# A change to a kernel

A Trainium2 kernel in Tile. Each change is traced through the code before it is run; then its result is given, and at the end why.

## The inputs

From the reference program:

~~~python
D_MODEL = 1024
BATCH = 1
SEQ = 256
DEPTH = 1
N_META = 16
DN_HEADS = 4
DN_HEAD_DIM = 128
DN_WIDTH = DN_HEADS * DN_HEAD_DIM
DN_CONV = 4
DN_CHUNK = 64
SB_HEADS = 8
SB_HEAD_DIM = 64
SB_WIDTH = SB_HEADS * SB_HEAD_DIM
SB_BLOCK = 128
N_BRANCH = 2
IN_COLS = 4 * DN_WIDTH + 2 * DN_HEADS + 3 * SB_WIDTH + N_BRANCH * D_MODEL
SPLIT_POINTS = [3 * DN_WIDTH, 4 * DN_WIDTH, 4 * DN_WIDTH + DN_HEADS, 4 * DN_WIDTH + 2 * DN_HEADS,
                4 * DN_WIDTH + 2 * DN_HEADS + 3 * SB_WIDTH]
COL_DN_V0 = 2 * DN_WIDTH
COL_SB_V0 = 4 * DN_WIDTH + 2 * DN_HEADS + 2 * SB_WIDTH
N_GROUPS = 4
EXPERTS_PER_GROUP = 8
TOP_K_IN_GROUP = 2
EXPERT_FF = 256
DEEPNORM_ALPHA = (2.0 * DEPTH) ** 0.25
DEEPNORM_BETA = (8.0 * DEPTH) ** -0.25
LN_EPS = 1e-5
RMS_EPS = 1e-6
DEPTH_2 = 2
N_MIXERS = 3
N_HEADS = 8
HEAD_DIM = D_MODEL // N_HEADS
ROT_DIM = HEAD_DIM // 4
ROPE_THETA = 500000.0
MOBA_BLOCK = 256
MOBA_TOPK = 3
Q_CHUNK = 16
POOL_WINDOWS = (2, 4, 8, 16)
CONV_WIDTH = 3
def setup_inputs(seed=0):
    out = dict(first_inputs(seed))
    for name, value in second_inputs(seed + 1).items():
        if name != "x":
            out[name + "_2"] = value
    return out
def setup_inputs(seed=0):
    import zlib
    import numpy as np
    out = dict(_drawn_inputs(seed))
    spreads = {}
    factors = {'b_gate': 8.0,
     'dn_norm_g': 7.009,
     'router_group_b': 8.0,
     'router_expert_b': 8.0,
     'norm_mix_2': 4.647,
     'norm_final_2': 22.976,
     'norm_mlp_2': 7.479,
     'pool_scale_2': 8.0}
    for name, (base, spread) in spreads.items():
        noise = np.random.default_rng([zlib.crc32(name.encode()), seed]).standard_normal(out[name].shape)
        drawn = base * np.exp(spread * noise) if base else spread * noise
        out[name] = __import__('jax').numpy.asarray(drawn.astype(out[name].dtype))
    for name, factor in factors.items():
        out[name] = (out[name] * factor).astype(out[name].dtype)
    return out
~~~

## The kernel

This version passes the check below. Parts that the changes do not touch are left out, as marked.

~~~python
from contextlib import ExitStack, nullcontext
import numpy as np
import concourse.bass as bass
import concourse.tile as tile
from concourse import mybir
from concourse.bass import ds
from concourse._compat import with_exitstack
F32 = mybir.dt.float32
F32R = mybir.dt.float32r
I32 = mybir.dt.int32
AF = mybir.ActivationFunctionType
OP = mybir.AluOpType
AX = mybir.AxisListType
PSUM = bass.MemoryType.PSUM
D = 1024
SEQ = 256
# ... lines 17 to 21 left out
CAP = 32
# ... lines 23 to 36 left out
N_LAST1 = 2
N_LAST2 = 4
# ... lines 39 to 52 left out
def _consts():
# ... lines 54 to 56 left out
    parts = {}
    parts["ident"] = np.eye(128)
    parts["ones"] = np.ones((128, 128))
    parts["strict"] = np.where(i > j, 1.0, 0.0)
    tri = np.where(i <= j, 0.0, NEG)
    parts["iota"] = np.broadcast_to(np.arange(32.0) - 1000.0, (128, 32))
    parts["rev4"] = np.broadcast_to(4.0 - np.arange(4.0), (128, 4))
    parts["eid"] = np.broadcast_to(np.concatenate([np.arange(32) // 4, np.arange(32) % 4]).astype(float), (128, 64))
    fr = np.float32(500000.0) ** (-np.arange(0, 32, 2, dtype=np.float32) / np.float32(32.0))
    parts["freq"] = np.broadcast_to(fr[None].astype(np.float32), (128, 16))
    parts["nincl"] = np.where(i >= j, 0.0, NEG)
    for s in (1, 2, 4, 8, 16, 32, 64):
        same = (i // (2 * s)) == (j // (2 * s))
        parts[f"lev{s}"] = np.where(same & ((i // s) % 2 == 1) & ((j // s) % 2 == 0), 1.0, 0.0)
    blk = (i // 32 == j // 32) & (i % 32 < 16) & (j % 32 < 16)
    parts["nincl_m"] = np.where(blk & (i >= j), 0.0, NEG)
    parts["strict_m"] = np.where(blk & (i > j), 1.0, 0.0)
# ... lines 74 to 78 left out
    parts["sbmask"] = sb
# ... lines 80 to 83 left out
    parts["zmask"] = zm
# ... lines 85 to 87 left out
    parts["sel3"] = s3
    parts["hmask"] = (np.arange(4)[None, :] == j // 32).astype(float)
    parts["causal"] = np.concatenate([tri, np.zeros((128, 128)), tri], axis=1)
    off, o = {}, 0
    for n, a in parts.items():
        off[n] = (o, a.shape[1])
        o += a.shape[1]
    arr = np.concatenate([np.asarray(a, np.float32) for a in parts.values()], axis=1)
# ... lines 96 to 123 left out
STILL = [False] * 24 + [True] * 8 + [u for u in UP for _ in range(2)] + [True] * 2 + [u for u in UP for _ in range(2)]
# ... lines 125 to 143 left out
def host_arrays(inp):
# ... lines 145 to 176 left out
    parts = {"dn": wst(w_in[:, 0:1536]),
# ... lines 178 to 183 left out
    pre = np.stack([parts[n][i] for n, i in PRE_ORDER])
# ... lines 185 to 200 left out
    def mlp(up, down):
        u = pair(wst(up), 2).reshape(8, 2, 128, 2048)
        d = down.reshape(8, 2, 2, 128, 1024).transpose(0, 1, 3, 2, 4).reshape(8, 2, 128, 2048)
        o = [u[0]]
        for g in range(8):
            o += [u[g + 1], d[g]] if g < 7 else [d[g]]
        return np.concatenate(o, axis=0)
# ... lines 208 to 210 left out
    post = [qkv, pair(wst(f["attn_w_o_2"][0]), 2), mlp(f["mlp_w_up_2"][0], f["mlp_w_down_2"][0]),
            pw, mlp(f["mlp_w_up_2"][1], f["mlp_w_down_2"][1])]
    a["wpost"] = np.ascontiguousarray(np.concatenate(post, axis=0))
    return a
@with_exitstack
def tile_hybrid_block(ctx: ExitStack, tc: tile.TileContext, A, out, dump=None, stop=99):
    nc = tc.nc
    V, S, G, PE = nc.vector, nc.scalar, nc.gpsimd, nc.tensor
    dump = dump or (lambda *a: None)
    perm = ctx.enter_context(tc.tile_pool(name="perm", bufs=1))
    small = ctx.enter_context(tc.tile_pool(name="small", bufs=2))
    ring = ctx.enter_context(tc.tile_pool(name="ring", bufs=N_RING))
    cvt = ctx.enter_context(tc.tile_pool(name="cvt", bufs=2))
    early = ctx.enter_context(tc.tile_pool(name="early", bufs=1))
    cvp = [cvt]
    act1 = ctx.enter_context(tc.tile_pool(name="act1", bufs=1))
    cst = perm.tile([128, _NPERM], F32, name="cst")
    colv = perm.tile([128, _NV], F32, name="colv")
    wrt = perm.tile([128, 288], F32, name="wrt")
    rcb = perm.tile([128, 2, 36], F32, name="rcb")
    perm.tile([128, PAD], F32, name="pad")
    def C(n, p=slice(0, 128)):
        o, w = _COFF[n]
        return cst[p, o:o + w] if o < _NPERM else cpre[p, o - _NPERM:o - _NPERM + w]
    def col(n, i):
        o, _ = _VCOLS[n]
        return colv[:, o + i:o + i + 1]
    def row(n, pool, tag="row"):
        o, w = _ROWS[n]
        t = pool if tag is None else pool.tile([128, w], F32, tag=tag, name="row_" + n)
        src = A["rowv"]
        nc.sync.dma_start(t, bass.AP(tensor=src.tensor, offset=src.offset + o, ap=[[0, 128], [1, w]]))
        return t
    def load_chunk(dram, i, pool=None):
        t = (pool or ring).tile([128, 2048], F32, tag="w", name="wraw")
        nc.sync.dma_start(t, dram[i])
        return t
    def split_into(hi, lo, src, sub=None, after=(None, None)):
        with tc.issue_after(after[0].ins) if after[0] else nullcontext():
            S.copy(hi, src)
        with tc.issue_after(after[1].ins) if after[1] else nullcontext():
            (sub or V).tensor_tensor(lo, src, hi.bitcast(F32), op=OP.subtract)
    class Stream:
        def __init__(self, dram, n_chunks, g_halves=(), extra={}, still=()):
            self.g_halves, self.extra, self.depth, self.still = g_halves, extra, 2, still
            self.after = (None, None)
            self.dram, self.i, self.n, self.raw, self.q, self.got = dram, 0, n_chunks, [], [], 0
        def load(self, n):
            while self.got < min(n, self.n):
                self.raw.append(load_chunk(self.dram, self.got))
                self.got += 1
        def split(self):
            i, q = divmod(self.i, 2)
            self.i += 1
            if q == 0:
                self.load(i + N_RING)
                self.cur = self.raw.pop(0)
            s = slice(q * 1024, q * 1024 + 1024)
            pool, tag = self.extra.get(self.i - 1) or (cvp[self.i // 2 % len(cvp)], "cv")
            if self.still:
                o = SHIFT if self.still[self.i - 1] else 0
                w = pool.tile([128, 2048 + 64], F32R, tag=tag, name="wsplit")
                wh, wl = w[:, o:o + 1024], w[:, o + 1024:o + 2048]
            else:
                w = pool.tile([128, 2048], F32R, tag=tag, name="wsplit")
                wh, wl = w[:, :1024], w[:, 1024:]
            split_into(wh, wl, self.cur[:, s], G if self.i - 1 in self.g_halves else V, self.after)
            self.q.append((wh, wl))
        def ahead(self):
            while self.i < 2 * self.n and len(self.q) < self.depth:
                self.split()
        def half(self):
            self.ahead()
            return self.q.pop(0)
    def ws_half(stream, m0, nk, xh, xl, width, fn, newbank):
        wh, wl = stream.half()
        for q in range(8 // nk):
            p = newbank()
            for k in range(nk):
                o = (q * nk + k) * 128
                PE.matmul(p[:, :width], wh[:, o:o + 128], xh[:, k, :], start=k == 0, stop=False)
# ... lines 292 to 297 stand in the diff
        for k in range(8):
            o = slice(k * 128, k * 128 + 128)
            for (wh, wl), p in zip(ws, ps_):
                PE.matmul(p[:, :width], wh[:, o], xh[:, k, :], start=k == 0, stop=False)
                PE.matmul(p[:, :width], wl[:, o], xh[:, k, :], start=False, stop=False)
        for m, (wh, wl), p in zip(ms, ws, ps_):
            for k in range(8):
                o = slice(k * 128, k * 128 + 128)
                PE.matmul(p[:, :width], wh[:, o], xl[:, k, :], start=False, stop=k == 7)
            fn(m, p)
    def xs_half(stream, k0, nk, xh, xl, banks, t0=0):
        wh, wl = stream.half()
        for k in (k0, k0 + 1):
            w1 = wh[:, (k - k0) * 512:(k - k0 + 1) * 512]
            w2 = wl[:, (k - k0) * 512:(k - k0 + 1) * 512]
            for c in range(2):
                tsl = slice(t0 + c * 128, t0 + c * 128 + 128)
                PE.matmul(banks[c], xh[:, k, tsl], w1, start=k == 0, stop=False)
                PE.matmul(banks[c], xh[:, k, tsl], w2, start=False, stop=False)
                PE.matmul(banks[c], xl[:, k, tsl], w1, start=False, stop=k == nk - 1)
    def xs_front(stream, n, nk, xh, xl, banks):
        ws = [stream.half() for _ in range(n)]
        for part in range(2):
            for i, k in [(k // 2, k) for k in range(2 * n)]:
                w = ws[i][part][:, k % 2 * 512:k % 2 * 512 + 512]
                for x_ in (xh,) if part else (xh, xl):
                    for c in range(2):
                        PE.matmul(banks[c], x_[:, k, c * 128:c * 128 + 128], w, start=k == 0 and not part and x_ is xh,
                                  stop=part == 1 and k == nk - 1)
    RS_A, RS_C = 2.38924456, 0.703952253
    RS_Q = (-3.0 / 8.0 * RS_C ** 5, 10.0 / 8.0 * RS_C ** 3, -15.0 / 8.0 * RS_C)
    def rsqrt(x, shape):
        P, n = shape
        y = small.tile([128, 12], F32, tag="rs_y", name="rs_y")[:P, :n]
        z = small.tile([128, 12], F32, tag="rs_z", name="rs_z")[:P, :n]
        t = small.tile([128, 12], F32, tag="rs_t", name="rs_t")[:P, :n]
        ti = small.tile([128, 12], I32, tag="rs_i", name="rs_i")[:P, :n]
        V.tensor_scalar(ti, x.bitcast(I32), 1, None, op0=OP.arith_shift_right)
        V.tensor_scalar(y.bitcast(I32), ti, -1.0, float(0x5F1FFFF9), op0=OP.mult, op1=OP.add)
        V.tensor_tensor(t, y, y, op=OP.mult)
        V.tensor_tensor(t, t, x, op=OP.mult)
        V.scalar_tensor_tensor(z, t, -RS_A, y, op0=OP.add, op1=OP.mult)
        V.tensor_tensor(t, z, z, op=OP.mult)
        V.tensor_tensor(t, t, x, op=OP.mult)
        V.tensor_scalar(y, t, RS_Q[0], RS_Q[1], op0=OP.mult, op1=OP.add)
        V.tensor_tensor(y, y, t, op=OP.mult)
        V.scalar_tensor_tensor(y, y, RS_Q[2], z, op0=OP.add, op1=OP.mult)
        return y
    def rsqrt1(x):
        P = x.shape[0]
        ti = small.tile([128, 1], I32, tag="r1_i", name="r1_i", bufs=4)[:P]
        y, z, t = [small.tile([128, 1], F32, tag=f"r1_{k}", name="r1", bufs=4)[:P] for k in "yzt"]
        V.tensor_scalar(ti, x.bitcast(I32), 1, None, op0=OP.arith_shift_right)
        V.tensor_scalar(y.bitcast(I32), ti, -1.0, float(0x5F1FFFF9), op0=OP.mult, op1=OP.add)
        V.scalar_tensor_tensor(t, y, x, y, op0=OP.mult, op1=OP.mult)
        V.scalar_tensor_tensor(z, t, -RS_A, y, op0=OP.add, op1=OP.mult)
        V.scalar_tensor_tensor(t, z, x, z, op0=OP.mult, op1=OP.mult)
        V.tensor_scalar(y, t, RS_Q[0], RS_Q[1], op0=OP.mult, op1=OP.add)
        V.tensor_tensor(y, y, t, op=OP.mult)
        V.scalar_tensor_tensor(y, y, RS_Q[2], z, op0=OP.add, op1=OP.mult)
        return y
    def moments(mv, s):
        s = s if isinstance(s, list) else [s[:, 0:512], s[:, 512:1024]]
        P = s[0].shape[0]
        st = small.tile([128, 2, 6], F32, tag="bnst", name="bnst", bufs=4)
        for q in range(2):
            V.bn_stats(st[:P, q, :], s[q])
        V.bn_aggr(mv[:P], st[:P].rearrange("p a b -> p (a b)"))
        return P
    def ln_stats(s, eps=1e-5):
        mv = small.tile([128, 2], F32, tag="mv", name="mv", bufs=4)
        P = moments(mv, s)
        V.tensor_scalar(mv[:P, 1:2], mv[:P, 1:2], eps, None, op0=OP.add)
        return mv[:P, 0:1], rsqrt1(mv[:P, 1:2])
    def rescale(dst, src, mu, r, by_s):
        if not by_s:
            return V.tensor_scalar(dst, src, mu, r, op0=OP.subtract, op1=OP.mult)
        else:
            nm = small.tile([128, 1], F32, tag="nm", name="nm")[:dst.shape[0]]
            V.scalar_tensor_tensor(nm, mu, -1.0, r, op0=OP.mult, op1=OP.mult)
            return S.activation(dst, src, AF.Identity, bias=nm, scale=r)
    v3 = lambda t: t.rearrange("p (h d) -> p h d", d=128)
    HS = [slice(h * 128, (h + 1) * 128) for h in range(4)]
# ... lines 381 to 421 left out
    rows = (h0[:, 0, :], h0[:, 1, :], m_sb)
    mv3 = small.tile([128, 3, 2], F32, tag="mv3", name="mv3", bufs=1)
    G.memset(mv3, 1.0)
    for i, src in enumerate(rows):
# ... lines 426 to 429 left out
    for i, src in enumerate(rows):
        n = src.shape[0]
        front = rescale(src, src, mv3[:n, i, 0:1], r3[:n, i:i + 1], i == 1)
    wpre.after = (None, front)
    wpre.split()
    wpre.after = (None, None)
# ... lines 436 to 482 left out
        V.scalar_tensor_tensor(cv(m), cv(m), 1.0, ac, op0=OP.add, op1=OP.mult)
    st = mix.tile([128, T], F32, name="st")
    hs = mix.tile([128, 3, T], F32, name="hs")
    q32 = slice(32, 36)
    CH = ((0, 16), (16, 144), (144, 272))
    def ab_columns():
# ... lines 489 to 495 left out
        S.copy(hs[0:4, 0, :], p[0:4, :T])
# ... lines 497 to 503 left out
    def invert(At, n, levels, nm):
# ... lines 505 to 516 left out
        S.copy(X, p[:, :W])
        for s in levels:
            last = s == levels[-1]
# ... lines 520 to 526 left out
            S.copy(U, pu[:, :W])
# ... lines 528 to 531 left out
            if not last:
# ... lines 533 to 545 left out
    def delta():
# ... lines 547 to 568 left out
        for i, (a, b) in enumerate(CH):
# ... lines 570 to 573 left out
            for h in range(4):
                S.activation(junk(b - a), p[:b - a, HS[h]], AF.Square, accum_out=ssk[:b - a, i * 4 + h:i * 4 + h + 1])
# ... lines 576 to 578 left out
        for i, (a, b) in enumerate(CH):
# ... lines 580 to 587 left out
            S.copy(kT[:, :, a:b], v3(p)[:, :, :n])
        yield
        for c in range(2):
# ... lines 591 to 594 left out
            S.copy(t[:, :128], p[:, :128])
# ... lines 596 to 598 left out
        for q in (0, 32, 96):
            qs = slice(q, q + 4)
# ... lines 601 to 657 left out
        for h in range(4):
            sq = mix.tile([128, T], F32, tag="cacc", name="sq", bufs=3)
            S.activation(sq, cq[:, h, :], AF.Square)
# ... lines 661 to 669 left out
        for c in range(2):
# ... lines 671 to 674 left out
            S.copy(vr[c], v3(p))
# ... lines 676 to 678 left out
        S.copy(mrow, p[:, :256].rearrange("p (a d) -> p a d", d=128))
# ... lines 680 to 699 left out
        S.copy(Sst, p)
        oraw = mix.tile([128, 2, 512], F32, tag="cvv", name="oraw")
        yield
        for c in range(2):
# ... lines 704 to 739 left out
            for h in range(4):
                S.activation(junk(128), oraw[:, c, HS[h]], AF.Square, accum_out=ss[:, h:h + 1])
# ... lines 742 to 752 left out
    def stick(j, sb):
# ... lines 754 to 758 left out
        hps = [slice(0, 64), slice(64, 128)]
# ... lines 760 to 762 left out
        S.copy(vrow[:16, 0, :], p[:16, 0:128])
        S.copy(vrow[:, 1:3, :], p[:, 128:384].rearrange("p (a d) -> p a d", d=128))
# ... lines 765 to 767 left out
        S.activation(e, e, AF.Exp, scale=-1.0)
        S.activation(e, e, AF.Ln, bias=1.0)
        yield
        V.scalar_tensor_tensor(e, zs, 0.0, e, op0=OP.max, op1=OP.add)
# ... lines 772 to 780 left out
        for h in range(2):
# ... lines 782 to 786 left out
            S.copy(wt[:, h, :], pt[:, 0:384])
# ... lines 788 to 798 left out
    def gate(m):
        ws_half(wpre, m, 8, hh[:, :, META:], hl[:, :, META:], SEQ,
# ... lines 801 to 803 left out
    def fill():
        sb = None
        pz2 = [None, None]
        for kind, m in FILL:
            if kind == "sb":
# ... lines 809 to 811 left out
                ws_half(wpre, m, 8, hh[:, :, o:], hl[:, :, o:], T - o, lambda m_, p: S.copy(sb[:, m_ % 3, o:], p[:, :T - o]),
# ... lines 813 to 871 left out
    for n, m in enumerate(DN_ORDER):
        if n >= FRONT:
            ws_half(wpre, m, 8, hh, hl, T, dn_evac, bank)
# ... lines 875 to 900 left out
    for c in range(2):
# ... lines 902 to 906 left out
        for i in range(BS_AT[c], BS_AT[c + 1]):
            ws_half(wpre, 2 * i, 4, osh, osl, SEQ, sb_evac, bank)
# ... lines 909 to 914 left out
    for i in range(BS_AT[2], 4):
        ws_half(wpre, 2 * i, 4, osh, osl, SEQ, sb_evac, bank)
# ... lines 917 to 925 left out
    for i in range(4):
        ws_half(wpre, 2 * i, 4, odh, odl, SEQ, dn_merge, bank)
# ... lines 928 to 933 left out
    def mixed(c):
        for n in range(2):
            sl = (slice(None), c, slice(n * 512, n * 512 + 512))
            V.scalar_tensor_tensor(h0[sl], h0[sl], ALPHA, pw[n][c], op0=OP.mult, op1=OP.add)
    px.close()
    bank2 = bank4 = bank
    def accs():
        return [[bank("acc") for _ in range(2)] for _ in range(2)]
    evac_i = [0]
    def evac(dst, src):
        evac_i[0] += 1
        if evac_i[0] % 2:
            S.copy(dst, src)
# ... lines 947 to 959 left out
    for c in range(2):
        mixed(c)
        for kq in range(2):
# ... lines 963 to 965 left out
            S.copy(hT[:, c, kq * 4:kq * 4 + 4, :], v3(p))
# ... lines 967 to 978 left out
        V.tensor_tensor(o, a, b, op=op)
# ... lines 980 to 987 left out
    V.tensor_reduce(gm2, goh, axis=AX.X, op=OP.max)
# ... lines 989 to 1020 left out
    V.tensor_reduce(gs, ge_, axis=AX.X, op=OP.add)
# ... lines 1022 to 1043 left out
        V.tensor_scalar(nb, cnt, float(CAP), None, op0=OP.is_gt)
        for m_ in range(2, SEQ // CAP):
            V.scalar_tensor_tensor(nb, cnt, float(CAP * m_), nb, op0=OP.is_gt, op1=OP.add)
        V.tensor_tensor_scan(ci, nb, nb, 0.0, op0=OP.add, op1=OP.bypass)
# ... lines 1048 to 1051 left out
    def gather(g, Gt):
        xt = moe.tile([128, 8, 128], F32, tag="xt", name="xt")
        def part(k0, k1):
            p = bank2()
# ... lines 1056 to 1094 left out
        V.tensor_tensor(a1, a1, kf, op=OP.add)
# ... lines 1096 to 1105 left out
        V.tensor_scalar(act, cx, ctr, None, op0=OP.is_le)
        V.scalar_tensor_tensor(act, ci, ctr, act, op0=OP.is_gt, op1=OP.mult)
        off = rt([32], "xoff", tag="xoff")
        V.tensor_scalar(off, cx, ctr, float(CAP), op0=OP.subtract, op1=OP.mult)
# ... lines 1110 to 1125 left out
    def spare_tokens(act, off):
# ... lines 1127 to 1137 left out
        px_ = bank2()
# ... lines 1139 to 1142 left out
        xx = rt([8, CAP], "xx")
        V.tensor_tensor(xx, px_[:, :8 * CAP].rearrange("p (k s) -> p k s", s=CAP),
                        colv[:, lg:lg + 8, None].to_broadcast([128, 8, CAP]), op=OP.mult)
        V.tensor_tensor(xx, xx, colv[:, lb:lb + 8, None].to_broadcast([128, 8, CAP]), op=OP.add)
        pp = bank2()
# ... lines 1148 to 1151 left out
        return xx, pm
    def spare_block(xx, pm, weights, loop=False):
        pg = bank2()
        for k in range(8):
            if k % 2 == 0:
                w = weights(k // 2)
            PE.matmul(pg[:CAP, :], xx[:, k, :], w[:, (k % 2) * 512:(k % 2 + 1) * 512], start=k == 0, stop=k == 7)
# ... lines 1159 to 1161 left out
        pt = bank2()
# ... lines 1163 to 1165 left out
        S.copy(hT.rearrange("p q s -> p (q s)"), pt[:, :2 * CAP])
        for n in range(2):
            ys = moe.tile([128, 512], F32, tag="xt" if loop else "ys" + "hl"[n], name="xys")[:CAP]
            w = weights(4 + n)
            py = bank2()
            for q in range(2):
                PE.matmul(py[:CAP, :], hT[:, q, :], w[:, q * 512:(q + 1) * 512], start=q == 0, stop=q == 1)
            S.copy(ys, py[:CAP, :])
            for c in range(2):
                PE.matmul(ya[c][n], pm[:, c * 128:(c + 1) * 128], ys, start=False, stop=False)
        V.tensor_scalar(ctr, ctr, 1.0, None, op0=OP.add)
    def overflow(wx):
        act, off, whoi = who_is_next()
        eg, ej = where(whoi)
        xx, pm = spare_tokens(act, off)
# ... lines 1181 to 1184 left out
        spare_block(xx, pm, weights, True)
    first, place = [], []
# ... lines 1187 to 1192 left out
    def places_of(Gc):
        pP = bank2()
# ... lines 1195 to 1218 left out
    def down(py, sl, hT, w, i, c0=0):
# ... lines 1220 to 1226 left out
    for g in range(NG):
# ... lines 1228 to 1236 left out
        pg = bank2()
# ... lines 1238 to 1255 left out
                    for c in range(2):
                        for n in range(2):
                            PE.matmul(ya[c][n], ident, res[:, c, n * 512:(n + 1) * 512], start=False, stop=False)
            if k == 5:
                Pm, Pw = places_of(Gt)
                if g + 1 < NG:
                    Gt = one_hot(g + 1)
        hid = moe.tile([128, 256], F32, tag="hid", name="hid")
        S.activation(hid, pg[:, :256], AF.Silu)
        V.tensor_tensor(hid, hid, pg[:, 256:], op=OP.mult)
        if g + 1 < NG:
            xt, part = gather(g + 1, Gt)
            part(0, 4)
            part(4, 8)
        pt = bank2()
        for i in range(2):
            PE.transpose(pt[:, i * 128:(i + 1) * 128], hid[:, i * 128:(i + 1) * 128], ident)
        hT = moe.tile([128, 2, 128], F32, tag="hT", name="hT")
        evac(hT, pt[:, :256].rearrange("p (q s) -> p q s", s=128))
        full, hf = slice(0, 512), (slice(0, 256), slice(256, 512))
        py = bank2()
        for i in range(2):
            down(py, full, hT, chunk(), i)
            prefetch(n_slots)
        pend.append((g, 0, Pm, weighted([(full, py)], Pw)))
        if g < NG - 1:
            py = bank2()
            for i in range(2):
                down(py, full, hT, chunk(), i)
                prefetch(n_slots)
            flush()
            pend.append((g, 1, Pm, weighted([(full, py)], Pw)))
        else:
            warm(WARM2)
            wx = slot()
            with tc.issue_after(last_load[0].ins):
                n_x = nc.values_load(n_ext[0:1, 0:1], min_val=0, max_val=14)
            with tc.For_i(0, n_x, 1):
                overflow(wx)
            py = [bank2()[:, :256], bank2()[:, :256]]
            for i in range(2):
                w = chunk()
                for q in range(2):
                    down(py[q], hf[q], hT, w, i)
            flush()
            pend.append((g, 1, Pm, weighted(list(zip(hf, py)), Pw)))
            flush()
        if g == NG - 2:
            res = slot().rearrange("p (c d) -> p c d", d=D)
            for o, op in ((lg, OP.mult), (lb, OP.add)):
                for q in range(2):
                    p = bank2()
                    for k in range(4):
                        PE.matmul(p[:, HS[k]], colv[:, o + 4 * q + k:o + 4 * q + k + 1].to_broadcast([128, 128]), ident,
                                  start=True, stop=True)
                    for c in range(2):
                        hs_ = slice(q * 512, (q + 1) * 512)
                        V.scalar_tensor_tensor(res[:, c, hs_], p, ALPHA, (h0 if op == OP.mult else res)[:, c, hs_],
                                               op0=OP.mult, op1=op)
    with tc.issue_after(added[0].ins):
        warm(WARM3)
    mv2 = small.tile([128, 2, 2], F32, tag="mv2", name="mv2", bufs=1)
    for c in range(2):
        moments(mv2[:, c, :], ya[c])
    V.tensor_scalar(mv2[:, :, 1], mv2[:, :, 1], 1e-5, None, op0=OP.add)
    r2 = rsqrt(mv2[:, :, 1], (128, 2))
    nm = small.tile([128, 1], F32, tag="nm", name="nm")
    V.scalar_tensor_tensor(nm, mv2[:, 0, 0:1], -1.0, r2[:, 0:1], op0=OP.mult, op1=OP.mult)
    for n in range(2):
        ns = slice(n * 512, n * 512 + 512)
        S.activation(h0[:, 0, ns], ya[0][n], AF.Identity, bias=nm, scale=r2[:, 0:1])
        rows2 = V.tensor_scalar(h0[:, 1, ns], ya[1][n], mv2[:, 1, 0:1], r2[:, 1:2], op0=OP.subtract, op1=OP.mult)
    mx.close()
    r2x.close()
    post = ctx.enter_context(tc.tile_pool(name="post", bufs=1, reuse_waits="tile"))
    cvp.append(ctx.enter_context(tc.tile_pool(name="cvt2", bufs=2, reuse_waits="tile")))
    wpost = Stream(A["wpost"], 81, still=STILL)
    wpost.load(N_RING)
    def scaled(x, k, gname, xh, xl):
        S.activation(xh[:, k, :], x[:, k, :], AF.Copy, scale=col(gname, k))
# ... lines 1336 to 1344 stand in the diff
                     h0[:, c, k * 128:(k + 1) * 128], ident)
    pk = [pk[k // 2][:, (k % 2) * 256:(k % 2 + 1) * 256] for k in range(8)]
    for k in range(8):
        x3 = S.activation(xh[:, k, :], pk[k], AF.Identity, bias=gb2[:, 1, k:k + 1], scale=gb2[:, 0, k:k + 1])
        affine(k + 1, x[:, k, :], pk[k], col("ln2g", k), col("ln2b", k))
        low = V.scalar_tensor_tensor(xl[:, k, :], x[:, k, :], col("nmix0", k), xh[:, k, :].bitcast(F32),
                                     op0=OP.mult, op1=OP.subtract)
        if k % 2:
            wpost.after = (mark["ACT"] if k < 4 else high, low)
            wpost.split()
        if k == 3:
            high = x3
    wpost.after = (None, None)
    dump("h2", x)
    if stop <= 2:
        return
    def mean_square(x, m, acc):
        sq = post.tile([128, 2, SEQ], F32, tag="sq", name="sq", bufs=2)
        S.activation(sq, x[:, m - 1:m + 1, :], AF.Square)
        if not acc:
            acc.append(sq)
        elif m < 7:
            t = post.tile([128, 2, SEQ], F32, tag="acc", name="acc", bufs=2)
            G.tensor_tensor(t, acc[0], sq, op=OP.add)
            acc[0] = t
        else:
            acc.append(sq)
    def total(acc):
        t = post.tile([128, 2, SEQ], F32, tag="acc", name="acc", bufs=2)
        G.tensor_tensor(t, acc[0], acc[1], op=OP.add)
        t1 = post.tile([128, SEQ], F32, tag="acc1", name="acc1")
        G.tensor_tensor(t1, t[:, 0, :], t[:, 1, :], op=OP.add)
        return t1
    def rstd(s):
        t = small.tile([128, 2], F32, tag="ms", name="ms")
        V.tensor_scalar(t, s, 1.0 / D, 1e-6, op0=OP.mult, op1=OP.add)
        return [rsqrt1(t[:, c:c + 1]) for c in range(2)]
    def rstd_columns(acc):
        t = total(acc)
        p = bank()
        for c in range(2):
            PE.matmul(p[:, c:c + 1], t[:, c * 128:(c + 1) * 128], C("ones")[:, 0:1], start=True, stop=True)
        return rstd(p[:, :2])
    def to_rows():
        t = early.tile([128, 2048], F32, tag="w3", name="rows").rearrange("p (c d) -> p c d", d=D)
        for c in range(2):
            for n in range(2):
                p = bank()
                for k in range(4):
                    PE.transpose(p[:, HS[k]], x[:, n * 4 + k, c * 128:(c + 1) * 128], ident)
                evac(t[:, c, n * 512:(n + 1) * 512], p)
                yield t
    atx = ctx.enter_context(ExitStack())
    at = atx.enter_context(tc.tile_pool(name="at", bufs=1, reuse_waits="tile"))
    qkv_ = [early.tile([128, 2048], F32, tag=f"w{i}", name="qkv") for i in range(3)]
    qkT = [t.rearrange("p (h t) -> p h t", t=SEQ) for t in qkv_[:2]]
    vv = qkv_[2].rearrange("p (c d) -> p c d", d=D)
    oh_ = at.tile([128, 8, SEQ], F32R, name="oh")
    ol_ = at.tile([128, 8, SEQ], F32R, name="ol")
    causal = at.tile([128, 384], F32, name="causal")
    nc.sync.dma_start(causal, A["cst"][:, _NPRE:])
    SC = float(1.0 / np.sqrt(128.0))
    rs = [None, None]
    def rope_rows(n, pb):
        out_ = []
        for c in range(2):
            r = at.tile([128, 4, 128], F32, tag="qrow", name="qrow", bufs=4)
            S.activation(r.rearrange("p h d -> p (h d)"), pb[c], AF.Copy, scale=rs[c])
            sn = trig[:, 0, c, None, :].to_broadcast([128, 4, 16])
            cs = trig[:, 1, c, None, :].to_broadcast([128, 4, 16])
            t4 = at.tile([128, 4, 4, 16], F32, tag="rot", name="rot", bufs=2)
            x1, x2 = r[:, :, 0:16], r[:, :, 16:32]
            for i_, (u_, v_) in enumerate(((x1, cs), (x2, sn), (x2, cs), (x1, sn))):
                V.tensor_tensor(t4[:, i_], u_, v_, op=OP.mult)
            V.tensor_tensor(x1, t4[:, 0], t4[:, 1], op=OP.subtract)
            V.tensor_tensor(x2, t4[:, 2], t4[:, 3], op=OP.add)
            out_.append(r)
        def go():
            for c in range(2):
                p = bank4()
                for h in range(4):
                    PE.transpose(p[:, HS[h]], out_[c][:, h, :], ident)
                hf = n // 2
                evac(qkT[n % 2][:, hf * 4:hf * 4 + 4, c * 128:(c + 1) * 128], p.rearrange("p (h t) -> p h t", t=128))
        return go
    scs = {}
    def scores(h):
        p = bank4()
        PE.matmul(p[:, 0:128], qkT[0][:, h, 0:128], qkT[1][:, h, 0:128], start=True, stop=True)
        PE.matmul(p[:, 128:384], qkT[0][:, h, 128:256], qkT[1][:, h, :], start=True, stop=True)
        sc = at.tile([128, 512], F32, tag="qrow", name="sc", bufs=4)[:, :384]
        V.tensor_tensor(sc, p[:, :384], causal, op=OP.add)
        mx_ = at.tile([128, 4], F32, tag="mx", name="mx", bufs=5)
        V.tensor_reduce(mx_[:, 0:1], sc[:, 0:128], axis=AX.X, op=OP.max)
        V.tensor_reduce(mx_[:, 1:2], sc[:, 128:384], axis=AX.X, op=OP.max)
        V.tensor_scalar(mx_[:, 0:2], mx_[:, 0:2], -SC, None, op0=OP.mult)
        S.activation(sc[:, 0:128], sc[:, 0:128], AF.Exp, bias=mx_[:, 0:1], scale=SC, accum_out=mx_[:, 2:3])
        S.activation(sc[:, 128:384], sc[:, 128:384], AF.Exp, bias=mx_[:, 1:2], scale=SC, accum_out=mx_[:, 3:4])
        V.reciprocal(mx_[:, 2:4], mx_[:, 2:4])
        V.tensor_scalar(sc[:, 0:128], sc[:, 0:128], mx_[:, 2:3], None, op0=OP.mult)
        V.tensor_scalar(sc[:, 128:384], sc[:, 128:384], mx_[:, 3:4], None, op0=OP.mult)
        scs[h] = sc
    pts = {}
    def probs(h):
        p = bank4()
        for i_ in range(3):
            PE.transpose(p[:, HS[i_]], scs[h][:, HS[i_]], ident)
        pts[h] = at.tile([128, 384], F32, tag="pT", name="pT", bufs=3)
        evac(pts[h], p[:, :384])
    def values(h):
        hs_ = slice(h * 128, h * 128 + 128)
        po = bank4()
        PE.matmul(po[:, 0:256], vv[:, 0, hs_], pts[h][:, 0:256], start=True, stop=False)
        PE.matmul(po[:, 128:256], vv[:, 1, hs_], pts[h][:, 256:384], start=False, stop=True)
        split_into(oh_[:, h, :], ol_[:, h, :], po[:, :256])
    at_step = {}
    for t in HEADS.split():
        if t.isdigit():
            step = at_step[int(t[0]), int(t[1])] = []
        else:
            step.append(({"s": scores, "p": probs, "v": values}[t[0]], int(t[1])))
    def heads(n, k0):
        for f, h in at_step.get((n, k0), ()):
            f(h)
    acc = []
    for k in range(1, 8, 2):
        mean_square(x, k, acc)
    later = []
    for n in range(6):
        pb = [bank2(), bank2()]
        for k0 in range(0, 8, 2):
            if n or k0 > 2:
                xs_half(wpost, k0, 8, xh, xl, pb)
            elif k0 == 2:
                xs_front(wpost, 2, 8, xh, xl, pb)
            if n == 0 and k0 == RS_AT:
                rs[:] = rstd_columns(acc)
            if k0 == 2:
                for f in later:
                    f()
                later = []
            heads(n, k0)
        if n < 4:
            later.append(rope_rows(n, pb))
        else:
            for c in range(2):
                S.activation(vv[:, c, (n - 4) * 512:(n - 3) * 512], pb[c], AF.Copy, scale=rs[c])
    heads(6, 0)
    def residual(gname, xh, xl, acc):
        def fn(m, p):
            V.tensor_tensor(x[:, m, :], x[:, m, :], p[:, :SEQ], op=OP.add)
            scaled(x, m, gname, xh, xl)
# ... lines 1497 to 1503 stand in the diff
        ws_half(wpost, i, 8, oh_, ol_, SEQ, fn, bank2)
    atx.close()
# ... lines 1506 to 1512 stand in the diff
        r2 = post.tile([128, 64], F32, tag="r2", name="r2")[:, :2]
        def up(g):
            hh_ = post.tile([128, 4, SEQ], F32R, tag="mh", name="mhh", bufs=2)
            hl_ = post.tile([128, 4, SEQ], F32R, tag="ml", name="mhl", bufs=2)
# ... lines 1517 to 1527 stand in the diff
            PE.matmul(ac[c][n], hh_, wh, start=g == 0 and k == 0, stop=False)
            PE.matmul(ac[c][n], hh_, wl, start=False, stop=False)
            PE.matmul(ac[c][n], hl_, wh, start=False, stop=g == 7 and k == 3)
        def scale():
            p = bank2()
            for c in range(2):
                PE.matmul(p[:, c:c + 1], sums[:, c * 128:(c + 1) * 128], C("ones")[:, 0:1], start=True, stop=True)
            V.tensor_scalar(r2, p[:, :2], 1.0 / D, 1e-6, op0=OP.mult, op1=OP.add)
            V.reciprocal(r2, r2)
        quarters = [(c, n) for c in range(2) for n in range(2)]
        rows = to_rows()
        up(0)
        for g in range(8):
            if g < 7:
                up(g + 1)
            if g == 0:
                scale()
            if 0 < g < 5:
                t = next(rows)
            k = 0
            while k < 4:
                n_k = n_last if g == 7 and k + n_last == 4 else 1
                ws = [wpost.half() for _ in range(n_k)]
                for c, n in quarters:
                    for j in range(n_k):
                        down(g, k + j, ws[j], c, n)
                    if g == 7 and k + n_k == 4:
                        o = t[:, c, n * 512:(n + 1) * 512]
                        V.scalar_tensor_tensor(o, ac[c][n], r2[:, c:c + 1], o, op0=OP.mult, op1=OP.add)
                        after(c, n, o)
                k += n_k
        return t
    def square_sum(c, n, o, ss):
        sq = post.tile([128, 512], F32, tag="sq", name="sqr", bufs=2)
        S.activation(sq, o, AF.Square, scale=D ** -0.5, accum_out=ss[:, c, n:n + 1])
    def rstd_rows(c, ss):
        t = post.tile([128, 64], F32, tag="rst", name="rst")[:, :1]
        V.scalar_tensor_tensor(t, ss[:, c, 0:1], 1e-6, ss[:, c, 1:2], op0=OP.add, op1=OP.add)
        return rsqrt1(t)
    plx = ctx.enter_context(ExitStack())
    pl_ = plx.enter_context(tc.tile_pool(name="pool", bufs=1, reuse_waits="tile"))
    pmat = pl_.tile([128, 4, 272], F32, name="pmat")
    nc.sync.dma_start(pmat.rearrange("p g t -> p (g t)"), A["poolm"])
    ph = pl_.tile([128, 8, SEQ], F32R, name="ph")
    plo = pl_.tile([128, 8, SEQ], F32R, name="plo")
    ss = post.tile([128, 2, 32], F32, tag="rss", name="rss")[:, :, :2]
    def last(c, n, o):
        square_sum(c, n, o, ss)
        if n:
            r = rstd_rows(c, ss)
            if c:
# ... lines 1579 to 1585 stand in the diff
            o = k % 2 * 256 + c * 128
            PE.transpose(xt[k // 2][:, o:o + 128], rows[:, c, k * 128:(k + 1) * 128], ident)
    def windows(c):
        for k in range(8):
            g, o = k // 2, k % 2 * 256
            r = rows[:, :, k * 128:(k + 1) * 128]
            if c == 0:
                PE.matmul(pp[g][:, o:o + 128], r[:, 0, :], pmat[:, g, 0:128], start=True, stop=True)
            else:
                PE.matmul(pp[g][:, o + 128:o + 256], r[:, 1, :], pmat[:, g, 144:272], start=True, stop=False)
                PE.matmul(pp[g][:, o + 128:o + 144], r[:, 0, :], pmat[:, g, 128:144], start=False, stop=True)
    transposed(0)
    transposed(1)
    for k in range(4):
        S.copy(x[:, 2 * k:2 * k + 2, :].rearrange("p k t -> p (k t)"), xt[k])
    for g in range(4):
        pp.append(bank2())
    windows(0)
    windows(1)
    for kk in range(8):
# ... lines 1606 to 1612 stand in the diff
        for j in range(4):
            m = 4 * q + j
            p = bank4()
            for k in range(2):
                ws_ = slice((j * 2 + k) * 128, (j * 2 + k + 1) * 128)
                kk = m // 2 * 2 + k
                PE.matmul(p[:, :SEQ], wh[:, ws_], ph[:, kk, :], start=k == 0, stop=False)
                PE.matmul(p[:, :SEQ], wl[:, ws_], ph[:, kk, :], start=False, stop=False)
                PE.matmul(p[:, :SEQ], wh[:, ws_], plo[:, kk, :], start=False, stop=k == 1)
            V.scalar_tensor_tensor(x[:, m, :], p[:, :SEQ], col("pscale", m), x[:, m, :], op0=OP.mult, op1=OP.add)
            scaled(x, m, "nmlp1", xh, xl)
            if m % 2:
                mean_square(x, m, acc)
    plx.close()
    dump("x3", x)
    nf = row("norm_final", act1, "rowsA")
    ss = post.tile([128, 2, 32], F32, tag="rss", name="rss")[:, :, :2]
    fin = ctx.enter_context(tc.tile_pool(name="fin", bufs=1, reuse_waits="tile"))
    of = fin.tile([128, 2, D], F32, name="of")
    def last(c, n, o):
        square_sum(c, n, o, ss)
        G.tensor_tensor(of[:, c, n * 512:(n + 1) * 512], o, nf[:, n * 512:(n + 1) * 512], op=OP.mult)
        if n:
            r = rstd_rows(c, ss)
            for q in range(2):
                o = of[:, c, q * 512:(q + 1) * 512]
                if q:
                    S.activation(o, o, AF.Copy, scale=r)
# ... lines 1641 to 1647 stand in the diff
    nc = _bacc.Bacc("TRN2", target_bir_lowering=False, num_devices=1)
    host = host_arrays(inputs)
    arrays, aps = {}, {}
    for name, a in host.items():
        arrays[f"in_{name}_dram"] = a
        aps[name] = nc.dram_tensor(f"in_{name}_dram", a.shape, mybir.dt.from_np(a.dtype), kind="ExternalInput").ap()
    out = nc.dram_tensor("out_0_dram", (SEQ, D), F32, kind="ExternalOutput").ap()
    with tile.TileContext(nc) as tc:
        tile_hybrid_block(tc, aps, out)
    r = _run(nc, [arrays], core_ids=[0])
    return r.results[0]["out_0_dram"].reshape(1, SEQ, D)
~~~

## The check

Each version is built for the chip and then run in the instruction-level simulator with its race detector on. The run must end, and the outputs must be finite and agree with the reference within bounds. A version can fail by a data race, a semaphore race, a deadlock, NaN or inf, wrong values, a read of memory that it has not written, or a refusal by the build. The simulator fills memory that was never written with NaN and refuses most reads of bytes that still belong to an earlier tile. Tile gives a tile its slot at its first write; tiles of one tag take their slots in the order in which the code first writes them, while other ready work may be reordered; a deadlock over slots is found when the kernel is built.

## Change 1, to the kernel above

~~~diff
--- before.py
+++ after.py
@@ -292,6 +292,14 @@
                 PE.matmul(p[:, :width], wl[:, o:o + 128], xh[:, k, :], start=False, stop=False)
                 PE.matmul(p[:, :width], wh[:, o:o + 128], xl[:, k, :], start=False, stop=k == nk - 1)
             fn(m0 + q, p)
+    def ws_wide(stream, m, xx, fn, newbank):
+        wh, wl = stream.half()
+        p = newbank()
+        for k in range(8):
+            o = slice(k * 128, k * 128 + 128)
+            PE.matmul(p, wh[:, o], xx[:, k].rearrange("p q t -> p (q t)"), start=k == 0, stop=False)
+            PE.matmul(p[:, :SEQ], wl[:, o], xx[:, k, 0], start=False, stop=k == 7)
+        fn(m, p)
     def ws_front(stream, ms, xh, xl, width, fn, newbank):
         ws = [stream.half() for _ in ms]
         ps_ = [newbank() for _ in ms]
@@ -1336,9 +1344,10 @@
         V.scalar_tensor_tensor(xl[:, k, :], x[:, k, :], col(gname, k), xh[:, k, :].bitcast(F32),
                                op0=OP.mult, op1=OP.subtract)
     def parts():
-        return (post.tile([128, 8, SEQ], F32R, tag="xh", name="xh"), post.tile([128, 8, SEQ], F32R, tag="xl", name="xl"))
+        xx = post.tile([128, 8, 2, SEQ], F32R, tag="xx", name="xx")
+        return xx, xx[:, :, 0], xx[:, :, 1]
     x = post.tile([128, 8, SEQ], F32, name="x")
-    xh, xl = parts()
+    xx, xh, xl = parts()
     pk = [bank() for _ in range(4)]
     for k, c in [(k, c) for k in range(8) for c in range(2)]:
         PE.transpose(pk[k // 2][:, (k % 2) * 256 + c * 128:(k % 2) * 256 + c * 128 + 128],
@@ -1497,7 +1506,7 @@
             if m % 2:
                 mean_square(x, m, acc)
         return fn
-    xh, xl = parts()
+    xx, xh, xl = parts()
     acc = []
     fn = residual("nmlp0", xh, xl, acc)
     for i in range(8):
@@ -1506,7 +1515,7 @@
     dump("x1", x)
     if stop <= 3:
         return
-    def mlp(xh, xl, acc, n_last, after):
+    def mlp(xx, acc, n_last, after):
         ac = [[bank4("acc") for _ in range(2)] for _ in range(2)]
         hb = {}
         sums = total(acc)
@@ -1517,11 +1526,16 @@
             hb[g] = (hh_, hl_)
             def fn(m, p):
                 t = post.tile([128, SEQ], F32, tag="relu", name="relu", bufs=3)
-                S.activation(t, p[:, :SEQ], AF.Relu)
-                V.tensor_tensor(t, t, t, op=OP.mult)
+                S.copy(t, p[:, SEQ:])
+                V.tensor_tensor(t, t, p[:, :SEQ], op=OP.add)
+                if m % 2:
+                    S.activation(t, t, AF.Relu)
+                    S.activation(t, t, AF.Square)
+                else:
+                    V.scalar_tensor_tensor(t, t, 0.0, t, op0=OP.max, op1=OP.mult)
                 split_into(hh_[:, m, :], hl_[:, m, :], t)
             for m in range(4):
-                ws_half(wpost, m, 8, xh, xl, SEQ, fn, bank2)
+                ws_wide(wpost, m, xx, fn, bank2)
         def down(g, k, w, c, n):
             hh_, hl_ = [t[:, k, c * 128:(c + 1) * 128] for t in hb[g]]
             wh, wl = [t[:, n * 512:(n + 1) * 512] for t in w]
@@ -1579,7 +1593,7 @@
                 S.activation(pmat[:, :, 144:], pmat[:, :, 144:], AF.Copy, scale=r)
             else:
                 V.tensor_scalar(pmat[:, :, :144], pmat[:, :, :144], r, None, op0=OP.mult)
-    rows = mlp(xh, xl, acc, N_LAST1, last)
+    rows = mlp(xx, acc, N_LAST1, last)
     xt, pp = [bank2() for _ in range(4)], []
     def transposed(c):
         for k in range(8):
@@ -1606,7 +1620,7 @@
         p = pp[kk // 2][:, kk % 2 * 256:kk % 2 * 256 + 256]
         S.activation(ph[:, kk, :], p, AF.Copy, scale=col("nmix1", kk))
         V.scalar_tensor_tensor(plo[:, kk, :], p, col("nmix1", kk), ph[:, kk, :].bitcast(F32), op0=OP.mult, op1=OP.subtract)
-    xh, xl = parts()
+    xx, xh, xl = parts()
     acc = []
     for q in range(2):
         wh, wl = wpost.half()
@@ -1641,7 +1655,7 @@
                 else:
                     V.tensor_scalar(o, o, r, None, op0=OP.mult)
                 nc.sync.dma_start(out[c * 128:(c + 1) * 128, q * 512:q * 512 + 512], o)
-    mlp(xh, xl, acc, N_LAST2, last)
+    mlp(xx, acc, N_LAST2, last)
 def kernel(**inputs):
     import concourse.bacc as _bacc
     from concourse.bass_utils import run_bass_kernel_spmd as _run
~~~

### Trace

1. Hunks in order.
 (a) New `ws_wide`: one stream half, one PSUM bank from `newbank()`, a wide matmul and a `[:, :SEQ]` matmul per k.
 (b) `parts()`: tags `xh` and `xl` become one tag `xx`, `[128, 8, 2, SEQ]` F32R; it returns three values.
 (c) The second `parts()` call unpacks three values.
 (d) `mlp` takes `xx` in place of `xh, xl`.
 (e) `fn` in `up`: a copy from PSUM columns 256 to 511, an add of columns 0 to 255, then relu squared on S or V by the parity of `m`; `ws_half` becomes `ws_wide`.
 (f) The first `mlp` call. (g) The third `parts()` call. (h) The second `mlp` call.

2. Arithmetic of `ws_wide`. The old three products are wh·xh, wl·xh and wh·xl, all into `p[:, :width]`. Now `xx[:, k].rearrange("p q t -> p (q t)")` has columns 0 to 255 from q=0 (xh) and 256 to 511 from q=1 (xl).
 k=0: the wide matmul with `start=True` writes 512 columns; the narrow one adds wl·xh to columns 0 to 255.
 k=3: both add, with o=384 to 511.
 k=7: o=896 to 1023, both add, and the narrow one carries `stop=True`.
 At the end columns 0 to 255 hold wh·xh+wl·xh, and columns 256 to 511 hold wh·xl. Their sum is the old value up to the order of addition. The weight slices match the old ones: with nk=8 there is q=0 only, so o=k·128.

3. Does the start flag harm anything? Only one matmul per bank has `start=True`, and it covers the full 2 KiB of `p`. The Trainium skill, on the PSUM page, states that such a matmul clears the written bits of the whole bank in the quadrants it writes and sets those of its own columns. All 512 columns are thus overwritten at k=0, and both later kinds of matmul accumulate. No second group opens in this bank.

4. The right half never receives `stop=True`. Is that a refused or wrong read? The PSUM page says that `last_mm` has no observable effect on hardware, and that a synchronised read of a partial sum is allowed. As for the simulator, `values` in the passing kernel gives `po[:, 0:256]` with `stop=False` and then stops only `po[:, 128:256]`, after which `split_into` reads `po[:, :256]`. Columns 0 to 127 there are read without a stop of their own, and that version passes the same check. The semantics of the flag, together with this executed case, answer the question.

5. Operand legality of the matmuls. The moving operand is 512 wide, which is the limit of one matmul and one bank. `xx` has strides 4096, 512, 256, 1 per partition, so "(q t)" merges into 512 contiguous elements. Both operands are F32R: `wsplit` is F32R and `xx` is F32R. A 512-wide F32R moving operand already occurs in `xs_half`. Is the bank 512 wide? `xs_half` fills `banks[c]` from `bank2()` with w1 of 512 columns, so a whole `p` matches the shape.

6. The views. `xx[:, :, 0]` is `[128, 8, 256]` with step 512 along k; `xx[:, :, 1]` starts 256 elements later. Then `xh[:, k, :]` is elements 512k to 512k+255, and `xl[:, k, :]` is 512k+256 to 512k+511. For k=0, 3, 7 the xh ranges begin at 0, 1536 and 3584, and the last xl element is 4095. Nothing overlaps and nothing goes out of the tile. `.bitcast(F32)` works on a unit-step slice of equal element size. In `xs_half`, `xh[:, k, tsl]` is 128 contiguous elements as before.

7. Who writes what `ws_wide` reads? For the first `mlp`, the second `parts()` gives the tile; `residual("nmlp0", xh, xl, acc)` calls `scaled(x, m, ...)`, with the o-projection loop `for i in range(8)` giving each m once, so all eight xh and xl slices are written. For the second, q=0,1 and j=0..3 give m=0..7, each with `scaled(x, m, "nmlp1", xh, xl)`. The `xx` name at each call is the tile unpacked by the same `parts()`. All three printed sites unpack three.

8. Slot reuse of `xx`. It has one slot. The second tile is first written after the qkv products, whose matmuls are all coded before it. The third is first written in the pooling loop, after all `up(g)` of the first `mlp`. No later-coded instruction reads the old tile, so the wait for the slot points only backwards and cannot close a cycle. Space: 8·256·4 = 8192 bytes twice becomes 8·2·256·4 = 16384 bytes, no growth.

9. The new `fn`, hazards. `S.copy(t, p[:, SEQ:])` reads PSUM on ScalarE, which is legal. `V.tensor_tensor(t, t, p[:, :SEQ])` has one PSUM input, within the limit of one. Could S and V touch the same bank together? V reads `t`, which S writes, so the read-after-write dependency orders them. The PE is ordered before by the data, and the next user of that bank after V by slot release.

10. The new `fn`, values. m=0 and 2: `scalar_tensor_tensor(t, t, 0.0, t, max, mult)` gives max(t,0)·t = relu(t)². m=1 and 3: Relu then Square in place, the same value. Same-engine read-after-write needs a wait according to the vector page of the Trainium skill; these are plain tile accesses outside any critical section, so their dependencies are tracked. Each in-place operand is identical to its output, so no partial overlap arises. `split_into` follows, with `t` written by then in both arms.

11. Tag `relu` has 3 slots, one `t` per m, last read by the subtract of the same `fn`. For m=3, `S.copy` waits for the subtract of m=0, which needs only `t` and `hh_` of m=0. No reverse edge appears. PSUM demand is unchanged: four accumulators and one bank per m, now released after V's add. The stream still consumes one half per m, so the order of weight chunks is preserved.

12. Weighing. No fault was found in values, ordering, slots, space or operand rules. The riskiest new access is `S.copy(t, p[:, SEQ:])`, a read of columns without a stop of their own. It is closed by the k=0 wide `start` that writes those columns, and by the partly stopped read of `po[:, :256]` in `values`. What remains is an unseen rule of the builder about the flags. Forecast: the version should pass.

Verdict before the run: it passes the check (chance of passing: 91 in 100).

### Result

The version passed the check. It also gave the right result on a Trainium2 chip.

## Why change 1 passed

A near version was refused by the build:

~~~text
AssertionError: tensor_tensor: in0 and in1 cannot both be in PSUM; an instruction reads at most one non-scalar input from PSUM (copy one to SBUF first)
  line 1549, in mlp: up(0)
  line 1534, in up: ws_wide(wpost, m, xx, fn, bank2)
  line 302, in ws_wide: fn(m, p)
  line 1529, in fn: V.tensor_tensor(t, p[:, :SEQ], p[:, SEQ:], op=OP.add)
~~~

From that version to this one:

~~~diff
--- before.py
+++ after.py
@@ -1527,7 +1527,11 @@
             def fn(m, p):
                 t = post.tile([128, SEQ], F32, tag="relu", name="relu", bufs=3)
-                V.tensor_tensor(t, p[:, :SEQ], p[:, SEQ:], op=OP.add)
-                S.activation(t, t, AF.Relu)
-                S.activation(t, t, AF.Square)
+                S.copy(t, p[:, SEQ:])
+                V.tensor_tensor(t, t, p[:, :SEQ], op=OP.add)
+                if m % 2:
+                    S.activation(t, t, AF.Relu)
+                    S.activation(t, t, AF.Square)
+                else:
+                    V.scalar_tensor_tensor(t, t, 0.0, t, op0=OP.max, op1=OP.mult)
                 split_into(hh_[:, m, :], hl_[:, m, :], t)
             for m in range(4):
~~~

The riskiest place is where the two half sums meet. `ws_wide` leaves wh·xh + wl·xh in `p[:, :SEQ]` and wh·xl in `p[:, SEQ:]` of one PSUM bank, and `fn` has to add them on VectorE. The PSUM page states the rule: a VectorE instruction may take at most one tensor input from PSUM; with two, the chip reads the second as zeros and reports nothing. The builder enforces it.

The near version wrote `V.tensor_tensor(t, p[:, :SEQ], p[:, SEQ:], op=OP.add)`, and its message names that line: "in0 and in1 cannot both be in PSUM".

This version first runs `S.copy(t, p[:, SEQ:])`, which moves the right half into the SBUF tile `t`, then `V.tensor_tensor(t, t, p[:, :SEQ], op=OP.add)`, with one PSUM input. The other differing lines, relu squared by the parity of `m`, play no part in the refusal.

The sums are complete because the k=0 wide matmul starts all 512 columns, the narrow one follows in PE order, and each `parts()` caller fills both halves of `xx` for eight m or k.

The trace in hindsight. Step 9 decided it: "one PSUM input, within the limit of one" is the rule the near version broke. Step 12 ranked the read of columns without their own stop as riskiest; the pass settles that doubt for the simulator, and the right result on the chip supports it there. No conclusion is false, but step 11 is too narrow where it says the subtract "needs only `t` and `hh_`": it also writes `hl_`, whose slot of tag `ml` waits for the `down` matmuls of two groups earlier; these are coded before it, so there is still no reverse edge. Recounted: 2·8192 = 16384 bytes, last element 4095, o = 384 to 511 at k=3 and 896 to 1023 at k=7, all hold. Steps 5 and 11 rest partly on builder behaviour and the left-out definition of `bank`, to which `bank2` is set; its width is inferred from the 512-wide use in `xs_half`.

To carry over. When a change splits one accumulation into two column ranges of a PSUM bank and sums them afterwards, check that each VectorE instruction takes at most one tensor input from PSUM, and that a starting matmul in that bank and those quadrants comes before the matmuls of both ranges (here it covers both), with no other start there while either range is still accumulating.
